# Threshold-search update in top-k selection rewritten without a predicated copy, decay columns staged with a plain copy, and extra waits in the attention and indexer stages

A Trainium2 kernel in raw Bass, reviewed for correctness before it was run.

## The reference

~~~python
import jax, jax.numpy as jnp
from jax import lax
import numpy as np
D_MODEL = 1024
BATCH = 1
SEQ = 1024
DEPTH = 2
HEAD_DIM = 64
N_HEADS = D_MODEL // HEAD_DIM
N_HEADS_A = N_HEADS // 2
N_HEADS_B = N_HEADS - N_HEADS_A
N_HEADS_C = N_HEADS
IDX_HEADS = 16
IDX_DIM = 64
TOPK_MAX = 256
DIL_PATTERNS = ((128, 1), (512, 4), (2048, 16))
Q_BLOCK = 128
D_FF = 2816
CONV_WIDTH = 3
P_DIM = 256
ROPE_THETA = 10000.0
EPS = 1e-6
N_EVEN = (DEPTH + 1) // 2
N_ODD = DEPTH // 2
EVEN_SPLITS = (N_HEADS_A * HEAD_DIM,) * 3 + (N_HEADS_A,) + (N_HEADS_B * HEAD_DIM,) * 3 + (IDX_HEADS * IDX_DIM, IDX_DIM, IDX_HEADS)
WIN_EVEN = int(sum(EVEN_SPLITS))
WIN_ODD = 3 * N_HEADS_C * HEAD_DIM
kernel_name = "fox_dsa_dilated_hybrid_trunk"
def rmsnorm(x, g):
    xf = x.astype(jnp.float32)
    y = xf * lax.rsqrt(jnp.mean(xf * xf, axis=-1, keepdims=True) + EPS)
    return (y * g.astype(jnp.float32)).astype(x.dtype)
def rope(x, pos):
    half = x.shape[-1] // 2
    inv_freq = ROPE_THETA ** (-jnp.arange(half, dtype=jnp.float32) / half)
    ang = pos.astype(jnp.float32)[:, None] * inv_freq[None, :]
    cos = jnp.cos(ang)[None, :, None, :]
    sin = jnp.sin(ang)[None, :, None, :]
    xf = x.astype(jnp.float32)
    x1, x2 = xf[..., :half], xf[..., half:]
    return jnp.concatenate([x1 * cos - x2 * sin, x2 * cos + x1 * sin], axis=-1).astype(x.dtype)
def fox_attention(q, k, v, log_f):
    B, S, H, D = q.shape
    scale = D ** -0.5
    c = jnp.cumsum(log_f, axis=1).transpose(0, 2, 1)
    kpos = jnp.arange(S)
    def block(i):
        t0 = i * Q_BLOCK
        qb = lax.dynamic_slice_in_dim(q, t0, Q_BLOCK, axis=1)
        cb = lax.dynamic_slice_in_dim(c, t0, Q_BLOCK, axis=2)
        s = jnp.einsum('bqhd,bkhd->bhqk', qb, k, preferred_element_type=jnp.float32) * scale
        s = s + cb[..., :, None] - c[..., None, :]
        qpos = t0 + jnp.arange(Q_BLOCK)
        causal = kpos[None, :] <= qpos[:, None]
        prob = jax.nn.softmax(jnp.where(causal[None, None], s, -jnp.inf), axis=-1)
        return jnp.einsum('bhqk,bkhd->bqhd', prob.astype(v.dtype), v)
    out = lax.map(block, jnp.arange(S // Q_BLOCK))
    return out.transpose(1, 0, 2, 3, 4).reshape(B, S, H, D)
def dsa_attention(q, k, v, q_idx, k_idx, w_idx, topk):
    B, S, H, D = q.shape
    scale = D ** -0.5
    kpos = jnp.arange(S)
    gather = jax.vmap(lambda arr, idx: arr[idx])
    def block(i):
        t0 = i * Q_BLOCK
        qpos = t0 + jnp.arange(Q_BLOCK)
        qi = lax.dynamic_slice_in_dim(q_idx, t0, Q_BLOCK, axis=1)
        wi = lax.dynamic_slice_in_dim(w_idx, t0, Q_BLOCK, axis=1).astype(jnp.float32)
        qb = lax.dynamic_slice_in_dim(q, t0, Q_BLOCK, axis=1)
        logits = jnp.einsum('bqhd,bkd->bqhk', qi, k_idx, preferred_element_type=jnp.float32)
        score = jnp.einsum('bqh,bqhk->bqk', wi, jax.nn.relu(logits))
        visible = kpos[None, :] <= qpos[:, None]
        score = jnp.where(visible[None], score, -jnp.inf)
        _, sel = lax.top_k(score, topk)
        valid = sel <= qpos[None, :, None]
        ks = gather(k, sel)
        vs = gather(v, sel)
        s = jnp.einsum('bqhd,bqkhd->bhqk', qb, ks, preferred_element_type=jnp.float32) * scale
        s = jnp.where(valid[:, None], s, -jnp.inf)
        prob = jax.nn.softmax(s, axis=-1)
        return jnp.einsum('bhqk,bqkhd->bqhd', prob.astype(v.dtype), vs)
    out = lax.map(block, jnp.arange(S // Q_BLOCK))
    return out.transpose(1, 0, 2, 3, 4).reshape(B, S, H, D)
def dilated_window(q, k, v, window, dil):
    B, S, H, D = q.shape
    span = window // dil
    unit = dil * Q_BLOCK
    s_pad = -(-S // unit) * unit
    n_chunk = s_pad // unit
    scale = D ** -0.5
    def to_sub(x):
        x = jnp.pad(x, ((0, 0), (0, s_pad - S), (0, 0), (0, 0)))
        x = x.reshape(B, s_pad // dil, dil, H, D).transpose(0, 2, 1, 3, 4)
        return x.reshape(B, dil, n_chunk, Q_BLOCK, H, D)
    def with_prev(x):
        prev = jnp.pad(x, ((0, 0), (0, 0), (1, 0), (0, 0), (0, 0), (0, 0)))[:, :, :-1]
        return jnp.concatenate([prev, x], axis=3)
    qs = to_sub(q)
    kk = with_prev(to_sub(k))
    vv = with_prev(to_sub(v))
    s = jnp.einsum('brcqhd,brckhd->brchqk', qs, kk, preferred_element_type=jnp.float32) * scale
    qi = jnp.arange(Q_BLOCK)[:, None]
    kj = jnp.arange(2 * Q_BLOCK)[None, :]
    dist = qi + Q_BLOCK - kj
    band = (dist >= 0) & (dist <= span)
    before_start = (jnp.arange(n_chunk) == 0)[:, None, None] & (kj < Q_BLOCK)[None]
    mask = band[None] & ~before_start
    s = jnp.where(mask[None, None, :, None], s, -jnp.inf)
    m = jnp.max(s, axis=-1, keepdims=True)
    e = jnp.exp(s - m)
    den = jnp.sum(e, axis=-1)
    o = jnp.einsum('brchqk,brckhd->brcqhd', e, vv.astype(jnp.float32)) / den.transpose(0, 1, 2, 4, 3)[..., None]
    lse = (m[..., 0] + jnp.log(den)).transpose(0, 1, 2, 4, 3)
    o = o.reshape(B, dil, s_pad // dil, H, D).transpose(0, 2, 1, 3, 4).reshape(B, s_pad, H, D)[:, :S]
    lse = lse.reshape(B, dil, s_pad // dil, H).transpose(0, 2, 1, 3).reshape(B, s_pad, H)[:, :S]
    return o, lse
def dilated_attention(q, k, v):
    outs, lses = [], []
    for window, dil in DIL_PATTERNS:
        o, lse = dilated_window(q, k, v, window, dil)
        outs.append(o)
        lses.append(lse)
    alpha = jax.nn.softmax(jnp.stack(lses, axis=0), axis=0)
    return jnp.einsum('pbsh,pbshd->bshd', alpha, jnp.stack(outs, axis=0)).astype(q.dtype)
def even_mixer(h, w_in, b_f, qn_a, kn_a, qn_b, kn_b, w_out):
    B, S, _ = h.shape
    pos = jnp.arange(S)
    topk = min(TOPK_MAX, S // 4)
    proj = h @ w_in
    cuts = [int(c) for c in np.cumsum(EVEN_SPLITS)[:-1]]
    qa, ka, va, fa, qb, kb, vb, qi, ki, wi = jnp.split(proj, cuts, axis=-1)
    heads = lambda t, n: t.reshape(B, S, n, HEAD_DIM)
    qa = rmsnorm(heads(qa, N_HEADS_A), qn_a)
    ka = rmsnorm(heads(ka, N_HEADS_A), kn_a)
    log_f = jax.nn.log_sigmoid(fa.astype(jnp.float32) + b_f.astype(jnp.float32))
    out_a = fox_attention(qa, ka, heads(va, N_HEADS_A), log_f)
    qb = rope(rmsnorm(heads(qb, N_HEADS_B), qn_b), pos)
    kb = rope(rmsnorm(heads(kb, N_HEADS_B), kn_b), pos)
    qi = rope(qi.reshape(B, S, IDX_HEADS, IDX_DIM), pos) * (IDX_DIM ** -0.5)
    ki = rope(ki[:, :, None, :], pos)[:, :, 0, :]
    wi = wi * (IDX_HEADS ** -0.5)
    out_b = dsa_attention(qb, kb, heads(vb, N_HEADS_B), qi, ki, wi, topk)
    merged = jnp.concatenate([out_a.reshape(B, S, -1), out_b.reshape(B, S, -1)], axis=-1)
    return merged @ w_out
def odd_mixer(h, w_in, qn_c, kn_c, w_out):
    B, S, _ = h.shape
    pos = jnp.arange(S)
    q, k, v = jnp.split(h @ w_in, 3, axis=-1)
    q = rope(rmsnorm(q.reshape(B, S, N_HEADS_C, HEAD_DIM), qn_c), pos)
    k = rope(rmsnorm(k.reshape(B, S, N_HEADS_C, HEAD_DIM), kn_c), pos)
    v = v.reshape(B, S, N_HEADS_C, HEAD_DIM)
    return dilated_attention(q, k, v).reshape(B, S, -1) @ w_out
def causal_dwconv(x, w, b):
    c = x.shape[-1]
    y = lax.conv_general_dilated(x, w[:, None, :].astype(x.dtype), window_strides=(1,),
                                 padding=[(CONV_WIDTH - 1, 0)],
                                 dimension_numbers=('NWC', 'WIO', 'NWC'),
                                 feature_group_count=c)
    return y + b
def conv_ffn(h, w_gate, w_up, conv_w, conv_b, w_down):
    g = causal_dwconv(h @ w_gate, conv_w, conv_b)
    return (jax.nn.gelu(g) * (h @ w_up)) @ w_down
def setup_inputs(seed: int = 0) -> dict:
    key = jax.random.key(seed)
    ks = jax.random.split(key, 24)
    f32 = jnp.float32
    nrm = lambda k, shape, sc: jax.random.normal(k, shape, f32) * sc
    gain = lambda k, shape: 1.0 + 0.05 * jax.random.normal(k, shape, f32)
    return {
        "x": nrm(ks[0], (BATCH, SEQ, D_MODEL), 1.0),
        "p": nrm(ks[1], (DEPTH, BATCH, SEQ, P_DIM), 1.0),
        "norm_mix": gain(ks[2], (DEPTH, D_MODEL)),
        "w_in_even": nrm(ks[3], (N_EVEN, D_MODEL, WIN_EVEN), D_MODEL ** -0.5),
        "b_forget": 3.0 + 0.5 * jax.random.normal(ks[4], (N_EVEN, N_HEADS_A), f32),
        "q_norm_a": gain(ks[5], (N_EVEN, HEAD_DIM)),
        "k_norm_a": gain(ks[6], (N_EVEN, HEAD_DIM)),
        "q_norm_b": gain(ks[7], (N_EVEN, HEAD_DIM)),
        "k_norm_b": gain(ks[8], (N_EVEN, HEAD_DIM)),
        "w_in_odd": nrm(ks[9], (N_ODD, D_MODEL, WIN_ODD), D_MODEL ** -0.5),
        "q_norm_c": gain(ks[10], (N_ODD, HEAD_DIM)),
        "k_norm_c": gain(ks[11], (N_ODD, HEAD_DIM)),
        "w_out": nrm(ks[12], (DEPTH, D_MODEL, D_MODEL), 0.5 * D_MODEL ** -0.5),
        "norm_ffn": gain(ks[13], (DEPTH, D_MODEL)),
        "w_gate": nrm(ks[14], (DEPTH, D_MODEL, D_FF), D_MODEL ** -0.5),
        "w_up": nrm(ks[15], (DEPTH, D_MODEL, D_FF), D_MODEL ** -0.5),
        "conv_w": nrm(ks[16], (DEPTH, CONV_WIDTH, D_FF), CONV_WIDTH ** -0.5),
        "conv_b": nrm(ks[17], (DEPTH, D_FF), 0.02),
        "w_down": nrm(ks[18], (DEPTH, D_FF, D_MODEL), 0.5 * D_FF ** -0.5),
        "norm_ple": gain(ks[19], (DEPTH, D_MODEL)),
        "w_ple_gate": nrm(ks[20], (DEPTH, D_MODEL, D_MODEL), D_MODEL ** -0.5),
        "w_ple_proj": nrm(ks[21], (DEPTH, P_DIM, D_MODEL), 0.5 * P_DIM ** -0.5),
    }
def reference(x, p, norm_mix, w_in_even, b_forget, q_norm_a, k_norm_a, q_norm_b, k_norm_b,
              w_in_odd, q_norm_c, k_norm_c, w_out, norm_ffn, w_gate, w_up, conv_w, conv_b,
              w_down, norm_ple, w_ple_gate, w_ple_proj):
    for i in range(DEPTH):
        h = rmsnorm(x, norm_mix[i])
        j = i // 2
        if i % 2 == 0:
            x = x + even_mixer(h, w_in_even[j], b_forget[j], q_norm_a[j], k_norm_a[j],
                               q_norm_b[j], k_norm_b[j], w_out[i])
        else:
            x = x + odd_mixer(h, w_in_odd[j], q_norm_c[j], k_norm_c[j], w_out[i])
        h = rmsnorm(x, norm_ffn[i])
        x = x + conv_ffn(h, w_gate[i], w_up[i], conv_w[i], conv_b[i], w_down[i])
        gate = jax.nn.sigmoid(rmsnorm(x, norm_ple[i]) @ w_ple_gate[i])
        x = x + gate * (p[i] @ w_ple_proj[i])
    return x
_drawn_inputs = setup_inputs
def setup_inputs(seed=0):
    import zlib
    import numpy as np
    out = dict(_drawn_inputs(seed))
    spreads = {}
    factors = {'norm_mix': 4.154,
     'q_norm_a': 8.0,
     'k_norm_a': 8.0,
     'q_norm_b': 8.0,
     'k_norm_b': 8.0,
     'q_norm_c': 8.0,
     'k_norm_c': 8.0,
     'conv_b': 6.852,
     'norm_ple': 8.0}
    for name, (base, spread) in spreads.items():
        noise = np.random.default_rng([zlib.crc32(name.encode()), seed]).standard_normal(out[name].shape)
        drawn = base * np.exp(spread * noise) if base else spread * noise
        out[name] = __import__('jax').numpy.asarray(drawn.astype(out[name].dtype))
    for name, factor in factors.items():
        out[name] = (out[name] * factor).astype(out[name].dtype)
    return out
~~~

## The kernel before

This version passed the check below.

Parts that the change does not touch are left out, as marked.

~~~python
from contextlib import ExitStack
import numpy as np
import concourse.bass as bass
from concourse import mybir
ALU = mybir.AluOpType
ACT = mybir.ActivationFunctionType
AX_X = mybir.AxisListType.X
F32 = mybir.dt.float32
F32R = mybir.dt.float32r
I32 = mybir.dt.int32
P = 128
D = 1024
SEQ = 1024
NT = SEQ // P
KD = D // P
HD = 64
FF = 2816
NFB = FF // P
PD = 256
IDXH = 16
TOPK = 256
TSEL = TOPK // P
EPS = 1e-6
NEG = -1e30
DIL = ((128, 1), (512, 4), (2048, 16))
SCALE = HD ** -0.5
QA, KA, VA, QB, KB_, VB, QI = (512 * n for n in range(7))
TAIL = 4096
F_AT, KI_AT, WI_AT = TAIL, TAIL + 8, TAIL + 72
TAILW = 88
EVEN_SRC = [0, 512, 1024, 1544, 2056, 2568, 3080, 3592]
def host_tables():
# ... lines 33 to 39 left out
    mult = np.zeros(dist.shape)
    for window, step in DIL:
        mult += (dist >= 0) & (dist <= window) & (dist % step == 0)
    dil = np.where(mult > 0, np.log(np.maximum(mult, 1)) / SCALE, NEG).astype(np.float32)
    square = np.stack([np.eye(P), np.triu(np.ones((P, P))), np.ones((P, P))]).astype(np.float32)
    bits = np.broadcast_to((1 << np.arange(30, -1, -1)).astype(np.int32), (P, 31))
    seen = (np.arange(P)[:, None] + P * np.arange(TSEL, NT)[None, :] + 1).astype(np.float32)
    return {"c_rope": rope, "c_mask": np.stack([causal, dil]), "c_square": square,
            "c_bits": np.ascontiguousarray(bits), "c_seen": seen}
def mm3(pe, out, a_hi, a_lo, b_hi, b_lo, start, stop):
    pe.matmul(out, a_hi, b_lo, start=start, stop=False)
    pe.matmul(out, a_lo, b_hi, start=False, stop=False)
    return pe.matmul(out, a_hi, b_hi, start=False, stop=stop)
class Stage:
# ... lines 54 to 61 left out
    def sb(self, name, shape, dt=F32):
        return self.ctx.enter_context(self.nc.sbuf_tensor(f"{self.name}_{name}", shape, dt))
    def ps(self, name, shape, dt=F32):
        return self.ctx.enter_context(self.nc.psum_tensor(f"{self.name}_{name}", shape, dt))
    def sem(self, name):
        self.used.append(self.nc.alloc_semaphore(f"{self.name}_{name}"))
# ... lines 68 to 150 left out
def dense_stage(nc, name, hi, lo, pieces, strip_w, chunks=2, store=None, resid=None, stats=None,
                loop=0, tails=0):
    S = len(pieces)
    kc = KD // chunks
    widths = [strip_w] * (S - 1) + [tails or strip_w]
    NB = 4
    stat_strips = stats.shape[2] * HD // strip_w if stats is not None else 0
    with Stage(nc, name) as st:
# ... lines 159 to 234 left out
        def _(dve):
# ... lines 236 to 240 left out
            def body(s, b, w, w_next):
                if w_next:
                    split(s + 1, 1 - b, w_next)
                for t in range(NT):
                    if resid is not None:
                        dve.wait_ge(filled, NT * s + t + 1)
                        cols = resid[:, t, bass.ds(s * strip_w, w)]
                        dve.tensor_tensor(cols, acc[:, t % NB, 0:w], cols, ALU.add).then_inc(bank_free, 1)
                    if stats is not None and (not isinstance(s, int) or s < stat_strips):
# ... lines 250 to 254 left out
                        g = w // HD
                        dve.tensor_reduce(stats[:, t, bass.ds(s * (strip_w // HD), g)],
                                          sq[:, 0:g * HD].rearrange("p (g d) -> p g d", d=HD), AX_X, ALU.add).then_inc(summed, 1)
            if stats is not None:
# ... lines 259 to 276 left out
def rstd_stage(nc, name, stats):
    n = stats.shape[1] * stats.shape[2]
    flat = stats[:, :, :].rearrange("p t g -> p (t g)")
    with Stage(nc, name) as st:
        half = st.sb("half", [P, n])
        step = st.sem("step")
        block = st.block()
        @block.gpsimd
        def _(pool):
            pool.memset(half[:], -0.5).then_inc(step, 1)
            pool.tensor_scalar(flat, flat, 1.0 / HD, EPS, ALU.mult, ALU.add).then_inc(step, 1)
            pool.wait_ge(step, 2)
            pool.tensor_tensor(flat, flat, half[:], ALU.pow).then_inc(step, 1)
            pool.wait_ge(step, 3)
def attention_stage(nc, name, proj, q_at, k_at, v_at, nh, rope, q_gain, k_gain, rstd, q_grp, k_grp,
                    masks, decay, merged, m_at, ident):
    AUG = 4 if decay is not None else 0
    with Stage(nc, name) as st:
# ... lines 295 to 298 left out
        rb = st.sb("rb", [P, 2, NT, HD])
        stage = st.sb("stage", [P, 2, 2, NT, HD + AUG])
        cs = st.sb("cs", [P, 2, NT, HD])
        cos_g = st.sb("cos_g", [P, 2, NT, HD])
# ... lines 303 to 306 left out
        kl = st.sb("kl", [P, 2, SEQ], F32R)
        qaug = st.sb("qaug", [P, 2, SEQ], F32R) if AUG else None
        kaug = st.sb("kaug", [P, 2, SEQ], F32R) if AUG else None
        p = st.sb("p", [P, 2, SEQ])
        pt = st.sb("pt", [P, 2, NT, P])
# ... lines 312 to 320 left out
        dup_in = [st.sem(f"dup_in{b}") for b in range(2)]
        (pool_step, raw_free, stage_ready, stage_free, turned, hi_done, lo_done) = (
            st.sem(n) for n in ("pool_step", "raw_free", "stage_ready", "stage_free", "turned", "hi_done", "lo_done"))
        (s_done, max_done, exp_done, ta_done, tb_done, ea_done, eb_done, pv_done, rden_ready, norm_done) = (
            st.sem(n) for n in ("s_done", "max_done", "exp_done", "ta_done", "tb_done", "ea_done", "eb_done",
                                "pv_done", "rden", "norm_done"))
        block = st.block()
        LOOP = nh // 2 - 1
# ... lines 329 to 335 left out
        def _(sp):
# ... lines 337 to 342 left out
            def load(h, b):
                for i, at in enumerate((q_at, k_at)):
                    sp.dma_start(raw[:, b, i, :, :],
                                 proj[:, bass.ds(h * HD + at, HD)].rearrange("(t p) c -> p t c", p=P)).then_inc(raw_in[b], 16)
            def dup(h, b):
                sp.wait_ge(lo_done, 4 * h + 4)
# ... lines 349 to 362 left out
        def _(pool):
            steps = [0]
            def link(ins):
                ins.then_inc(pool_step, 1)
                steps[0] += 1
            n_tab = 2 + (2 if rope is not None else 0)
            pool.wait_ge(tab_in, 16 * n_tab)
            if rope is not None:
                half = HD // 2
                for i in range(2):
                    bc = lambda a, b: gains[:, i:i + 1, a:b].to_broadcast([P, NT, b - a])
                    link(pool.tensor_tensor(cos_g[:, i, :, :], cs[:, 0, :, :], bc(0, HD), ALU.mult))
                    link(pool.tensor_tensor(sin_g[:, i, :, 0:half], cs[:, 1, :, 0:half], bc(half, HD), ALU.mult))
                    link(pool.tensor_tensor(sin_g[:, i, :, half:HD], cs[:, 1, :, half:HD], bc(0, half), ALU.mult))
                pool.wait_ge(pool_step, steps[0])
            base = steps[0]
            per_head = 6 if rope is not None else 6
            def body(h, b, more):
                at = [0]
                def go(ins):
                    ins.then_inc(pool_step, 1)
                    at[0] += 1
                def settle():
                    pool.wait_ge(pool_step, h * per_head + base + at[0])
                pool.wait_ge(raw_in[b], (h - b) * 16 + 32)
                for i, grp in enumerate((q_grp, k_grp)):
                    go(pool.tensor_tensor(xn[:, i, :, :], raw[:, b, i, :, :],
                                          rstd[:, :, bass.ds(h + grp, 1)].to_broadcast([P, NT, HD]), ALU.mult))
                settle()
                pool.sem_inc(raw_free, 1)
                pool.wait_ge(stage_free, 4 * h + 4)
                if rope is None:
                    for i in range(2):
                        go(pool.tensor_tensor(stage[:, b, i, :, 0:HD], xn[:, i, :, :],
                                              gains[:, i:i + 1, :].to_broadcast([P, NT, HD]), ALU.mult))
                        go(pool.tensor_scalar(stage[:, b, i, :, HD:HD + AUG], decay[:, :, bass.ds(h * 2 + i, 1), :].rearrange("p t o c -> p t (o c)"),
                                              1.0, None, ALU.mult))
                else:
                    half = HD // 2
                    flat = lambda x: x[:, :, :, :].rearrange("p i t d -> p (i t) d")
                    go(pool.tensor_tensor(flat(ra), flat(xn), flat(cos_g), ALU.mult))
                    go(pool.tensor_tensor(flat(rb)[:, :, 0:half], flat(xn)[:, :, half:HD], flat(sin_g)[:, :, 0:half], ALU.mult))
                    go(pool.tensor_tensor(flat(rb)[:, :, half:HD], flat(xn)[:, :, 0:half], flat(sin_g)[:, :, half:HD], ALU.mult))
                    settle()
                    go(pool.tensor_tensor(stage[:, b, :, :, :].rearrange("p i t d -> p (i t) d"), flat(ra), flat(rb), ALU.add))
                settle()
                pool.sem_inc(stage_ready, 1)
            with pool.Fori(0, nh // 2) as j:
                for b in range(2):
                    body(2 * j + b, b, True)
        def quarter_dst(i):
            return (q2, kh)[i]
        @block.scalar
        def _(act):
            def hi_part(h, b, n):
                i, half = n // 2, n % 2
                act.wait_ge(turned, 4 * h + n + 1)
                cols = slice(half * 512, half * 512 + 512)
                if AUG:
                    act.activation((qaug, kaug)[i][HD:HD + AUG, b, cols], ps_t[HD:HD + AUG, :], ACT.Copy)
                act.activation((q2, kh)[i][0:HD, b, cols], ps_t[0:HD, :], ACT.Copy).then_inc(hi_done, 1)
            def exps(u, t, b):
                act.wait_ge(max_done, u + 1)
                act.activation(p[:, t % 2, 0:(t + 1) * P], ps_s[:, t % 2, 0:(t + 1) * P], ACT.Exp,
                               bias=nmax[:, t % 2:t % 2 + 1], scale=-1.0, accum_out=den[:, t % 4:t % 4 + 1]).then_inc(exp_done, 1)
            def body(h, b, more):
                for t in range(NT):
                    u = h * NT + t
                    n = min(t + 1, 4)
                    act.wait_ge(ta_done, u + 1)
                    act.activation(pt[:, t % 2, 0:n, :], ps_pt[:, 0, 0:n * P].rearrange("p (k q) -> p k q", q=P),
                                   ACT.Copy).then_inc(ea_done, 1)
                    if t < 4 and more:
                        hi_part(h + 1, 1 - b, t)
                    if t + 2 < NT or more:
                        if t >= 4:
                            act.wait_ge(tb_done, h * 4 + (t - 3))
                        act.wait_ge(norm_done, u)
                        exps(u + 2, (t + 2) % NT, b)
            for n in range(4):
                hi_part(0, 0, n)
            for t in range(2):
                exps(t, t, 0)
            heads(act, body)
        @block.vector
        def _(dve):
            def lo_part(h, b, n):
                i, half = n // 2, n % 2
                cols = slice(half * 512, half * 512 + 512)
                dve.wait_ge(hi_done, 4 * h + n + 1)
                if i == 0:
                    dve.tensor_tensor(q2[HD:P, b, cols], ps_t[0:HD, :], q2[0:HD, b, cols].bitcast(F32), ALU.subtract).then_inc(lo_done, 1)
                else:
                    dve.tensor_tensor(kl[0:HD, b, cols], ps_t[0:HD, :], kh[0:HD, b, cols].bitcast(F32), ALU.subtract).then_inc(lo_done, 1)
            def row_max(u, t):
                dve.wait_ge(s_done, u + 1)
                s = ps_s[:, t % 2, 0:(t + 1) * P]
                dve.tensor_tensor_reduce(s, s, masks[t], -SCALE, 1e38, ALU.add, ALU.min,
                                         nmax[:, t % 2:t % 2 + 1]).then_inc(max_done, 1)
            def body(h, b, more):
                for t in range(NT):
                    u = h * NT + t
                    if t >= 4:
                        dve.wait_ge(tb_done, h * 4 + (t - 3))
                        dve.tensor_copy(pt[:, t % 2, 4:t + 1, :], ps_pt[:, 1, 0:(t - 3) * P].rearrange("p (k q) -> p k q", q=P)).then_inc(eb_done, 1)
                    if t < 4 and more:
                        lo_part(h + 1, 1 - b, t)
                    if t + 2 < NT or more:
                        row_max(u + 2, (t + 2) % NT)
                    dve.wait_ge(pv_done, u + 1)
                    dve.reciprocal(rden[:, t % 2:t % 2 + 1], den[:, t % 4:t % 4 + 1]).then_inc(rden_ready, 1)
                    dve.wait_ge(rden_ready, u + 1)
                    dve.tensor_scalar(merged[:, t, bass.ds(h * HD + m_at, HD)], ps_o[:, 0:HD], rden[:, t % 2:t % 2 + 1],
                                      None, ALU.mult).then_inc(norm_done, 1)
            for n in range(4):
                lo_part(0, 0, n)
            for t in range(2):
                row_max(t, t)
            heads(dve, body)
        @block.tensor
        def _(pe):
            def turn(h, b, n):
                i, half = n // 2, n % 2
                if n == 0:
                    pe.wait_ge(stage_ready, h + 1)
                if not isinstance(h, int) or 4 * h + n >= 1:
                    pe.wait_ge(lo_done, 4 * h + n)
                for k in range(4):
                    mm = pe.transpose(ps_t[0:HD + AUG, k * P:(k + 1) * P], stage[:, b, i, half * 4 + k, :], ident)
                mm.then_inc(turned, 1)
                pe.wait_ge(turned, 4 * h + n + 1)
                pe.sem_inc(stage_free, 1)
            def logits(h, t, b):
                for at in range(0, (t + 1) * P, 512):
                    end = min(at + 512, (t + 1) * P)
                    s = ps_s[:, t % 2, at:end]
                    q = q2[:, b, t * P:(t + 1) * P]
                    if AUG:
                        pe.matmul(s, qaug[HD:HD + AUG, b, t * P:(t + 1) * P], kaug[HD:HD + AUG, b, at:end], start=True, stop=False)
                    pe.matmul(s, q, kl[:, b, at:end], start=not AUG, stop=False)
                    mm = pe.matmul(s, q, kh[:, b, at:end], start=False, stop=True)
                mm.then_inc(s_done, 1)
            def head_ready(h, b):
                pe.wait_ge(dup_in[b], (h - b) * 16 + 32)
            def body(h, b, more):
                for t in range(NT):
                    u = h * NT + t
                    pe.wait_ge(exp_done, u + 1)
                    if not isinstance(h, int) or u >= 1:
                        pe.wait_ge(ea_done, u)
                    for k in range(min(t + 1, 4)):
                        mm = pe.transpose(ps_pt[:, 0, k * P:(k + 1) * P], p[:, t % 2, k * P:(k + 1) * P], ident)
                    mm.then_inc(ta_done, 1)
                    if t >= 4:
                        pe.wait_ge(eb_done, h * 4 + (t - 4))
                        for k in range(4, t + 1):
                            mm = pe.transpose(ps_pt[:, 1, (k - 4) * P:(k - 3) * P], p[:, t % 2, k * P:(k + 1) * P], ident)
                        mm.then_inc(tb_done, 1)
                    if t < 4 and more:
                        turn(h + 1, 1 - b, t)
# ... lines 523 to 533 left out
                    for k in range(t + 1):
                        mm = pe.matmul(ps_o[:, 0:HD], pt[:, t % 2, k, :], v[:, k, bass.ds(h * HD, HD)],
                                       start=(k == 0), stop=(k == t))
                    mm.then_inc(pv_done, 1)
# ... lines 538 to 544 left out
            heads(pe, body)
def decay_stage(nc, name, proj, b_forget, square, decay, nh):
    with Stage(nc, name) as st:
        f = st.sb("f", [P, NT, nh])
# ... lines 549 to 563 left out
        def _(dve):
# ... lines 565 to 569 left out
            dve.wait_ge(loaded, 32)
            link(dve.tensor_tensor(f[:], f[:], bias[:].to_broadcast([P, NT, nh]), ALU.add))
            dve.wait_ge(astep, 3)
            link(dve.scalar_tensor_tensor(lf[:], f[:], 0.0, a[:], ALU.min, ALU.subtract))
            dve.wait_ge(sums, 1)
            link(dve.tensor_scalar(c[:], ps[:], 1.0 / SCALE, None, ALU.mult))
            link(dve.tensor_copy(chi[:], c[:]))
            dec = decay[:, :, :, :].rearrange("p t (h i) c -> p t h i c", i=2)
            link(dve.memset(decay[:], 1.0))
            link(dve.tensor_copy(dec[:, :, :, 0, 0], chi[:].bitcast(F32)))
            link(dve.tensor_tensor(dec[:, :, :, 0, 1], c[:], chi[:].bitcast(F32), ALU.subtract))
# ... lines 581 to 600 left out
SELW = sel_at(NT)
NSEL = NT - TSEL
def indexer_stage(nc, name, proj, rope, score, ident):
    T0 = TSEL
    QW = NSEL * P
    with Stage(nc, name) as st:
        cs = st.sb("cs", [P, 2, NT, HD])
        ki = st.sb("ki", [P, NT, HD])
        wi = st.sb("wi", [P, NT, IDXH])
        raw = st.sb("raw", [P, 2, NSEL, HD])
        ra = st.sb("ra", [P, NT, HD])
        rb = st.sb("rb", [P, NT, HD])
        stage = st.sb("stage", [P, 2, NT, HD])
        q2 = st.sb("q2", [P, 2, QW], F32R)
        kh = st.sb("kh", [P, SEQ], F32R)
# ... lines 616 to 620 left out
        raw_in = [st.sem(f"raw_in{b}") for b in range(2)]
        (dup_in, pool_step, raw_free, stage_ready, stage_free, turned, hi_done, lo_done, s_done, relu_done, acc_done, zeroed, s_free) = (
            st.sem(n) for n in ("dup_in", "pool_step", "raw_free", "stage_ready", "stage_free", "turned", "hi_done",
                                "lo_done", "s_done", "relu_done", "acc_done", "zeroed", "s_free"))
        block = st.block()
        LOOP = IDXH // 2 - 1
        SC = HD ** -0.5 * IDXH ** -0.5
# ... lines 628 to 634 left out
        def _(sp):
# ... lines 636 to 640 left out
            def load(h, b):
                sp.dma_start(raw[:, b, :, :], proj[T0 * P:SEQ, bass.ds(h * HD + QI, HD)].rearrange("(t p) c -> p t c", p=P)).then_inc(raw_in[b], 16)
            load(0, 0)
            load(1, 1)
# ... lines 645 to 653 left out
        def _(pool):
            half = HD // 2
            def rotate(dst, x, t0, n, before):
                pool.tensor_tensor(ra[:, 0:n, :], x, cs[:, 0, t0:t0 + n, :], ALU.mult).then_inc(pool_step, 1)
                pool.tensor_tensor(rb[:, 0:n, 0:half], x[:, :, half:HD], cs[:, 1, t0:t0 + n, 0:half], ALU.mult).then_inc(pool_step, 1)
                pool.tensor_tensor(rb[:, 0:n, half:HD], x[:, :, 0:half], cs[:, 1, t0:t0 + n, half:HD], ALU.mult).then_inc(pool_step, 1)
                before(3)
                pool.tensor_tensor(dst, ra[:, 0:n, :], rb[:, 0:n, :], ALU.add).then_inc(pool_step, 1)
                before(4)
            pool.memset(score[:], 0.0).then_inc(zeroed, 1)
            pool.wait_ge(tab_in, 64)
            rotate(stage[:, 1, :, :], ki[:], 0, NT, lambda k: pool.wait_ge(pool_step, k))
            pool.sem_inc(stage_ready, 1)
            with pool.Fori(0, IDXH // 2) as j:
                for b in range(2):
                    h = 2 * j + b
                    pool.wait_ge(raw_in[b], (h - b) * 8 + 16)
                    pool.wait_ge(stage_free, h + 1)
                    rotate(stage[:, b, 0:NSEL, :], raw[:, b, :, :], T0, NSEL,
                           lambda k: pool.wait_ge(pool_step, h * 4 + (4 + k)))
                    pool.sem_inc(raw_free, 1)
                    pool.sem_inc(stage_ready, 1)
        halves = [(0, 4), (4, NSEL)]
        @block.scalar
        def _(act):
# ... lines 679 to 682 left out
            def body(h, b, more):
                for t in range(T0, NT):
                    u = h * NSEL + (t - T0)
                    act.wait_ge(s_done, u + 1)
                    act.wait_ge(acc_done, u)
                    act.activation(r[:, t % 2, 0:(t + 1) * P], ps_s[:, t % 2, 0:(t + 1) * P], ACT.Relu).then_inc(relu_done, 1)
# ... lines 689 to 697 left out
        def _(dve):
            def lo_part(h, b, n):
                lo_t, hi_t = halves[n]
                dve.wait_ge(hi_done, h * 2 + (3 + n))
                dve.tensor_tensor(q2[HD:P, b, lo_t * P:hi_t * P], ps_t[0:HD, n, 0:(hi_t - lo_t) * P],
                                  q2[0:HD, b, lo_t * P:hi_t * P].bitcast(F32), ALU.subtract).then_inc(lo_done, 1)
            def body(h, b, more):
                for t in range(T0, NT):
                    u = h * NSEL + (t - T0)
                    cols = score[:, sel_at(t):sel_at(t + 1)]
                    dve.wait_ge(relu_done, u + 1)
                    dve.sem_inc(s_free, 1)
                    dve.scalar_tensor_tensor(cols, r[:, t % 2, 0:(t + 1) * P], wi[:, t, bass.ds(h, 1)], cols,
                                             ALU.mult, ALU.add).then_inc(acc_done, 1)
                    if t - T0 < 2 and more:
                        lo_part(h + 1, 1 - b, t - T0)
            dve.sem_inc(acc_done, 1)
            dve.wait_ge(tab_in, 64)
            for n in range(2):
                dve.wait_ge(hi_done, n + 1)
                dve.tensor_tensor(kl[0:HD, n * 512:(n + 1) * 512], ps_t[0:HD, n, :],
                                  kh[0:HD, n * 512:(n + 1) * 512].bitcast(F32), ALU.subtract).then_inc(lo_done, 1)
            dve.tensor_scalar(wi[:], wi[:], SC, None, ALU.mult).then_inc(zeroed, 1)
            dve.wait_ge(zeroed, 2)
            for n in range(2):
                lo_part(0, 0, n)
            heads(dve, body)
        @block.tensor
        def _(pe):
            def turn(h, b, n):
                lo_t, hi_t = halves[n]
                if n == 0:
                    pe.wait_ge(stage_ready, h + 2)
                pe.wait_ge(lo_done, h * 2 + (1 + n))
                for k in range(lo_t, hi_t):
                    mm = pe.transpose(ps_t[0:HD, n, (k - lo_t) * P:(k - lo_t + 1) * P], stage[:, b, k, :], ident)
                mm.then_inc(turned, 1)
                if n == 1:
                    pe.wait_ge(turned, h * 2 + 4)
                    pe.sem_inc(stage_free, 1)
            def body(h, b, more):
                pe.wait_ge(lo_done, h * 2 + 4)
                for t in range(T0, NT):
                    u = h * NSEL + (t - T0)
                    pe.wait_ge(s_free, u + 1)
                    for at in range(0, (t + 1) * P, 512):
                        end = min(at + 512, (t + 1) * P)
                        q = q2[:, b, (t - T0) * P:(t - T0 + 1) * P]
                        pe.matmul(ps_s[:, t % 2, at:end], q, kl[:, at:end], start=True, stop=False)
                        mm = pe.matmul(ps_s[:, t % 2, at:end], q, kh[:, at:end], start=False, stop=True)
                    mm.then_inc(s_done, 1)
                    if t - T0 < 2 and more:
                        turn(h + 1, 1 - b, t - T0)
            pe.sem_inc(s_free, 2)
            pe.wait_ge(stage_ready, 1)
            for n in range(2):
                for k in range(4):
                    mm = pe.transpose(ps_t[0:HD, n, k * P:(k + 1) * P], stage[:, 1, n * 4 + k, :], ident)
                mm.then_inc(turned, 1)
            pe.wait_ge(turned, 2)
            pe.sem_inc(stage_free, 2)
            for n in range(2):
                turn(0, 0, n)
            pe.wait_ge(dup_in, 32)
            heads(pe, body)
def select_stage(nc, name, score, bits, seen, causal, y):
    with Stage(nc, name) as st:
        thr = st.sb("thr", [P, NSEL], I32)
        cand = st.sb("cand", [P, NSEL], I32)
        cnt = st.sb("cnt", [P, NSEL])
        ok = st.sb("ok", [P, NSEL], I32)
        sign = st.sb("sign", [P, NSEL])
        want = st.sb("want", [P, NSEL])
        tmp = st.sb("tmp", [P, NSEL])
        junk = st.sb("junk", [P, SELW])
        eq = st.sb("eq", [P, SEQ])
        zeros = st.sb("zeros", [P, SEQ])
        step = st.sem("step")
        block = st.block()
        tiles = [(t, slice(sel_at(t), sel_at(t + 1)), t - TSEL) for t in range(TSEL, NT)]
        @block.vector
        def _(dve):
            n = [0]
            def link(ins):
                ins.then_inc(step, 1)
                n[0] += 1
                dve.wait_ge(step, n[0])
            def tick(ins):
                ins.then_inc(step, 1)
                n[0] += 1
            link(dve.memset(zeros[:], 0.0))
            link(dve.memset(thr[:], 0))
            for t, cols, i in tiles:
                diag = slice(cols.stop - P, cols.stop)
                link(dve.tensor_tensor(score[:, diag], score[:, diag], causal[:, SEQ - P:SEQ], ALU.add))
                tick(dve.tensor_scalar(junk[:, cols], score[:, cols], 0.0, 0.0, ALU.is_ge, ALU.add, accum_out=cnt[:, i:i + 1]))
            dve.wait_ge(step, n[0])
            link(dve.tensor_scalar(tmp[:], cnt[:], float(TOPK), None, ALU.is_ge))
            link(dve.tensor_scalar(sign[:], tmp[:], 2.0, -1.0, ALU.mult, ALU.add))
            link(dve.tensor_scalar(want[:], seen, -1.0, float(2 * TOPK - 1), ALU.mult, ALU.add))
            link(dve.tensor_tensor(want[:], want[:], tmp[:], ALU.mult))
            link(dve.scalar_tensor_tensor(want[:], seen, float(TOPK - 1), want[:], ALU.subtract, ALU.add))
            for t, cols, i in tiles:
                diag = slice(cols.stop - P, cols.stop)
                link(dve.tensor_scalar(y[:, cols], score[:, cols], sign[:, i:i + 1], None, ALU.mult))
                link(dve.scalar_tensor_tensor(y[:, diag], causal[:, SEQ - P:SEQ], 4.0, y[:, diag], ALU.mult, ALU.add))
            before = n[0]
            per_bit = 3 + NSEL
            with dve.Fori(0, 31) as bit:
                dve.tensor_tensor(cand[:], thr[:], bits[:, bass.ds(bit, 1)].to_broadcast([P, NSEL]), ALU.bitwise_or).then_inc(step, 1)
                dve.wait_ge(step, bit * per_bit + (before + 1))
                for t, cols, i in tiles:
                    dve.tensor_scalar(junk[:, cols], y[:, cols], cand[:, i:i + 1].bitcast(F32), 0.0, ALU.is_ge, ALU.add,
                                      accum_out=cnt[:, i:i + 1]).then_inc(step, 1)
                dve.wait_ge(step, bit * per_bit + (before + 1 + NSEL))
                dve.tensor_tensor(ok[:], cnt[:], want[:], ALU.is_ge).then_inc(step, 1)
                dve.wait_ge(step, bit * per_bit + (before + 2 + NSEL))
                dve.copy_predicated(thr[:], ok[:], cand[:]).then_inc(step, 1)
                dve.wait_ge(step, bit * per_bit + (before + 3 + NSEL))
            n[0] = before + 31 * per_bit
            link(dve.tensor_tensor(sign[:], sign[:], thr[:].bitcast(F32), ALU.mult))
            for t, cols, i in tiles:
                w = (t + 1) * P
                g, s, level = y[:, cols], score[:, cols], sign[:, i:i + 1]
                tick(dve.tensor_scalar(g, s, level, 0.0, ALU.is_gt, ALU.add, accum_out=cnt[:, i:i + 1]))
                link(dve.tensor_scalar(eq[:, 0:w], s, level, None, ALU.is_equal))
                link(dve.tensor_scalar(tmp[:, i:i + 1], cnt[:, i:i + 1], -1.0, float(TOPK), ALU.mult, ALU.add))
                link(dve.tensor_tensor_scan(junk[:, 0:w], eq[:, 0:w], zeros[:, 0:w], 0.0, ALU.add, ALU.add))
                link(dve.scalar_tensor_tensor(junk[:, 0:w], junk[:, 0:w], tmp[:, i:i + 1], eq[:, 0:w], ALU.is_le, ALU.mult))
                link(dve.tensor_tensor(g, g, junk[:, 0:w], ALU.add))
                link(dve.tensor_scalar(s, g, 1.0, -NEG, ALU.subtract, ALU.mult))
def ffn_stage(nc, name, hi, lo, w_gate, w_up, w_down, conv_w, conv_b, x, ident):
    NG = NFB // 2
    with Stage(nc, name) as st:
        cw4 = st.sb("cw4", [4 * NFB, P])
        cw = st.sb("cw", [P, 4, NFB])
        raw = [st.sb(f"raw_{n}", [P, 2, 1024]) for n in "gud"]
        w_hi = [st.sb(f"w_hi_{n}", [P, 2, 1024], F32R) for n in "gud"]
        w_lo = [st.sb(f"w_lo_{n}", [P, 2, 1024], F32R) for n in "gud"]
        g = st.sb("g", [P, 2 + SEQ])
        c = st.sb("c", [P, 2, 512])
        act_f = st.sb("act_f", [P, 2, 512])
        a_hi = st.sb("a_hi", [P, 2, SEQ], F32R)
        a_lo = st.sb("a_lo", [P, 2, SEQ], F32R)
        ps_gu = st.ps("gu", [P, 2, 2, 512])
        ps_d = st.ps("d", [P, 4, 512])
        cw_in, cw_t, ready = st.sem("cw_in"), st.sem("cw_t"), st.sem("ready")
        raw_in = [[st.sem(f"raw_in_{n}{b}") for b in range(2)] for n in "gud"]
        w_hi_done, w_lo_done = st.sem("w_hi_done"), st.sem("w_lo_done")
        (gu_done, g_in, base_done, conv1, conv_done, gelu_done, prod_done, hi_done, lo_done, unit_free, down_done,
         added, group_done) = (st.sem(n) for n in ("gu_done", "g_in", "base_done", "conv1", "conv_done", "gelu_done", "prod_done",
                                       "hi_done", "lo_done", "unit_free", "down_done", "added", "group_done"))
        block = st.block()
        @block.sync
        def _(sp):
            sp.dma_start(cw4[0:3 * NFB, :], conv_w.rearrange("c (b p) -> (c b) p", p=P)).then_inc(cw_in, 16)
            sp.dma_start(cw4[3 * NFB:4 * NFB, :], conv_b.rearrange("(b p) -> b p", p=P)).then_inc(cw_in, 16)
            def load_gu(blk, b):
                for n, w in enumerate((w_gate, w_up)):
                    sp.dma_start(raw[n][:, b, :].rearrange("p (k n) -> p k n", n=P),
                                 w[:, bass.ds(blk * P, P)].rearrange("(k p) n -> p k n", p=P)).then_inc(raw_in[n][b], 16)
            def load_down(blk, b):
                sp.dma_start(raw[2][:, b, :], w_down[bass.ds(blk * P, P), :]).then_inc(raw_in[2][b], 16)
            for b in range(2):
                load_gu(b, b)
# ... lines 863 to 872 left out
        def _(act):
# ... lines 874 to 881 left out
            def unit(grp, b, half):
# ... lines 883 to 888 left out
                act.activation(g[:, 2 + half * 512:514 + half * 512], ps_gu[:, half, 0, :], ACT.Copy).then_inc(g_in, 1)
                act.activation(c[:, half, :], ps_gu[:, half, 0, :], ACT.Identity, bias=cw[:, 3, bass.ds(blk, 1)],
                               scale=cw[:, 2, bass.ds(blk, 1)]).then_inc(base_done, 1)
                act.wait_ge(conv_done, u + 1)
                act.activation(act_f[:, half, :], c[:, half, :], ACT.Gelu_apprx_tanh).then_inc(gelu_done, 1)
# ... lines 894 to 915 left out
        def _(dve):
# ... lines 917 to 920 left out
            def unit(grp, b, half):
# ... lines 922 to 925 left out
                dve.wait_ge(base_done, u + 1)
                dve.scalar_tensor_tensor(c[:, half, :], g[:, at - 1:at + 511], cw[:, 1, bass.ds(blk, 1)], c[:, half, :],
                                         ALU.mult, ALU.add).then_inc(conv1, 1)
                dve.wait_ge(conv1, u + 1)
                dve.scalar_tensor_tensor(c[:, half, :], g[:, at - 2:at + 510], cw[:, 0, bass.ds(blk, 1)], c[:, half, :],
                                         ALU.mult, ALU.add).then_inc(conv_done, 1)
                dve.wait_ge(gelu_done, u + 1)
# ... lines 933 to 996 left out
def ple_stage(nc, name, hi, lo, p_hi, p_lo, w_gate, w_proj, x):
    KP = PD // P
    KA_ = KD + KP
    CH = KA_ // 2
# ... lines 1001 to 1074 left out
def trunk(nc, a, out, until=None):
    tiles = lambda ap: ap.rearrange("(t p) c -> p t c", p=P)
    proj = nc.dram_tensor("proj", (SEQ, TAIL + TAILW), F32, kind="Internal").ap()
    Stage.used.clear()
    with Stage(nc, "k") as top:
# ... lines 1080 to 1083 left out
        for layer in range(2):
            L = f"l{layer}"
            even = layer == 0
            with Stage(nc, L + "mix") as mix:
# ... lines 1088 to 1105 left out
                with Stage(nc, L + "m") as ms:
                    merged = ms.sb("merged", [P, NT, D])
                    with Stage(nc, L + "att") as at:
# ... lines 1109 to 1111 left out
                        if even:
                            with Stage(nc, L + "fox") as fs:
                                decay = fs.sb("decay", [P, NT, 16, 4])
                                decay_stage(nc, L + "decay", proj, a["b_forget"][0], square, decay, 8)
                                attention_stage(nc, L + "foxa", proj, QA, KA, VA, 8, None, a["q_norm_a"][0], a["k_norm_a"][0],
                                                stats, QA // HD, KA // HD, sliding, decay, merged, 0, ident)
                            if until == L + "fox":
                                load_stage(nc, "o", [(tiles(out[0])[:, :, 0:512], merged[:, :, 0:512])])
# ... lines 1120 to 1122 left out
                            with Stage(nc, L + "sel") as ss:
                                y = ss.sb("y", [P, SELW])
                                bits = ss.sb("bits", [P, 31], I32)
                                seen = ss.sb("seen", [P, NSEL])
                                load_stage(nc, L + "bits", [(bits[:], a["c_bits"]), (seen[:], a["c_seen"])])
                                select_stage(nc, L + "sel", score, bits, seen[:], mask, y)
                            masks = sliding[:TSEL] + [score[:, sel_at(t):sel_at(t + 1)] for t in range(TSEL, NT)]
                            attention_stage(nc, L + "dsa", proj, QB, KB_, VB, 8, a["c_rope"], a["q_norm_b"][0], a["k_norm_b"][0],
# ... lines 1131 to 1168 left out
NAMES = ["x", "p", "norm_mix", "w_in_even", "b_forget", "q_norm_a", "k_norm_a", "q_norm_b", "k_norm_b",
         "w_in_odd", "q_norm_c", "k_norm_c", "w_out", "norm_ffn", "w_gate", "w_up", "conv_w", "conv_b",
         "w_down", "norm_ple", "w_ple_gate", "w_ple_proj"]
def kernel(**inputs):
# ... lines 1173 to 1177 left out
    aps = {n[3:]: nc.dram_tensor(n, v.shape, mybir.dt.from_np(v.dtype), kind="ExternalInput").ap() for n, v in arrays.items()}
    out = nc.dram_tensor("out", (1, SEQ, D), F32, kind="ExternalOutput").ap()
# ... lines 1180 to 1183 left out
~~~

## The change

The bitwise search for the top-k threshold now builds its result from arithmetic and logic instructions. The 0/1 verdict is multiplied by the current bit and then OR-ed into the running threshold, which replaces a predicated copy of the candidate. The decay columns of the forgetting attention reach the staging buffer through a copy in place of a multiply by one. The vector and tensor engines also state their dependence on the first logits and the first staged head with explicit waits.

~~~diff
--- before.py
+++ after.py
@@ -394,10 +394,10 @@
                 if rope is None:
                     for i in range(2):
                         go(pool.tensor_tensor(stage[:, b, i, :, 0:HD], xn[:, i, :, :],
                                               gains[:, i:i + 1, :].to_broadcast([P, NT, HD]), ALU.mult))
-                        go(pool.tensor_scalar(stage[:, b, i, :, HD:HD + AUG], decay[:, :, bass.ds(h * 2 + i, 1), :].rearrange("p t o c -> p t (o c)"),
-                                              1.0, None, ALU.mult))
+                        rows = decay[:, :, bass.ds(h * 2 + i, 1), :].rearrange("p t o c -> p t (o c)")
+                        go(pool.tensor_copy(stage[:, b, i, :, HD:HD + AUG], rows))
                 else:
                     half = HD // 2
                     flat = lambda x: x[:, :, :, :].rearrange("p i t d -> p (i t) d")
                     go(pool.tensor_tensor(flat(ra), flat(xn), flat(cos_g), ALU.mult))
@@ -455,8 +455,9 @@
                 else:
                     dve.tensor_tensor(kl[0:HD, b, cols], ps_t[0:HD, :], kh[0:HD, b, cols].bitcast(F32), ALU.subtract).then_inc(lo_done, 1)
             def row_max(u, t):
                 dve.wait_ge(s_done, u + 1)
+                dve.wait_ge(s_done, 1)
                 s = ps_s[:, t % 2, 0:(t + 1) * P]
                 dve.tensor_tensor_reduce(s, s, masks[t], -SCALE, 1e38, ALU.add, ALU.min,
                                          nmax[:, t % 2:t % 2 + 1]).then_inc(max_done, 1)
             def body(h, b, more):
@@ -486,8 +487,9 @@
                 if n == 0:
                     pe.wait_ge(stage_ready, h + 1)
                 if not isinstance(h, int) or 4 * h + n >= 1:
                     pe.wait_ge(lo_done, 4 * h + n)
+                pe.wait_ge(stage_ready, 1)
                 for k in range(4):
                     mm = pe.transpose(ps_t[0:HD + AUG, k * P:(k + 1) * P], stage[:, b, i, half * 4 + k, :], ident)
                 mm.then_inc(turned, 1)
                 pe.wait_ge(turned, 4 * h + n + 1)
@@ -728,8 +730,9 @@
                 lo_t, hi_t = halves[n]
                 if n == 0:
                     pe.wait_ge(stage_ready, h + 2)
                 pe.wait_ge(lo_done, h * 2 + (1 + n))
+                pe.wait_ge(stage_ready, 1)
                 for k in range(lo_t, hi_t):
                     mm = pe.transpose(ps_t[0:HD, n, (k - lo_t) * P:(k - lo_t + 1) * P], stage[:, b, k, :], ident)
                 mm.then_inc(turned, 1)
                 if n == 1:
@@ -801,9 +804,9 @@
                 diag = slice(cols.stop - P, cols.stop)
                 link(dve.tensor_scalar(y[:, cols], score[:, cols], sign[:, i:i + 1], None, ALU.mult))
                 link(dve.scalar_tensor_tensor(y[:, diag], causal[:, SEQ - P:SEQ], 4.0, y[:, diag], ALU.mult, ALU.add))
             before = n[0]
-            per_bit = 3 + NSEL
+            per_bit = 4 + NSEL
             with dve.Fori(0, 31) as bit:
                 dve.tensor_tensor(cand[:], thr[:], bits[:, bass.ds(bit, 1)].to_broadcast([P, NSEL]), ALU.bitwise_or).then_inc(step, 1)
                 dve.wait_ge(step, bit * per_bit + (before + 1))
                 for t, cols, i in tiles:
@@ -811,10 +814,12 @@
                                       accum_out=cnt[:, i:i + 1]).then_inc(step, 1)
                 dve.wait_ge(step, bit * per_bit + (before + 1 + NSEL))
                 dve.tensor_tensor(ok[:], cnt[:], want[:], ALU.is_ge).then_inc(step, 1)
                 dve.wait_ge(step, bit * per_bit + (before + 2 + NSEL))
-                dve.copy_predicated(thr[:], ok[:], cand[:]).then_inc(step, 1)
+                dve.tensor_tensor(ok[:], ok[:], bits[:, bass.ds(bit, 1)].to_broadcast([P, NSEL]), ALU.mult).then_inc(step, 1)
                 dve.wait_ge(step, bit * per_bit + (before + 3 + NSEL))
+                dve.tensor_tensor(thr[:], thr[:], ok[:], ALU.bitwise_or).then_inc(step, 1)
+                dve.wait_ge(step, bit * per_bit + (before + 4 + NSEL))
             n[0] = before + 31 * per_bit
             link(dve.tensor_tensor(sign[:], sign[:], thr[:].bitcast(F32), ALU.mult))
             for t, cols, i in tiles:
                 w = (t + 1) * P
~~~

## The check

The check is the build for the chip, then a run in the instruction-level simulator with its race detector on. The run must end, and the outputs must be finite and agree with the reference within bounds. The ways it can end:

A. it passes
B. a data race: two accesses to the same memory (SBUF, PSUM or DRAM) that nothing orders, a PSUM bank conflict among them
C. a semaphore race: a wait that different increments can meet, or an increment or clear that is not ordered with a wait and can change what the wait sees
D. deadlock or hang: instructions wait on each other for ever, whether the build finds the cycle, the simulator stops, or the run times out
E. NaN or inf turns up in an output or on the way
F. wrong values: finite, but they differ from the reference by more than the check allows
G. a read of memory that was never written or still holds another tile's data, or an access out of bounds
H. the build refuses the kernel: no space, an operand or instruction that the hardware rules do not allow, or a check of the builder such as low-precision accumulation
I. the chip stops the program with an error

## The review, before the run

**Threshold search, semaphore counts (`select_stage`).** This is the riskiest part, because every wait in the loop is computed from `per_bit`.
- One trip increments `step` once for `cand`, NSEL = 6 times for the counts, and once each for `is_ge`, the multiply and the OR. That is 10, and `per_bit = 4 + NSEL` is 10.
- The waits sit at offsets 1, 7, 8, 9 and 10 from `before`, each directly after the instruction that reaches that value.
- `before` is 2 + 12 + 5 + 12 = 31. The loop ends at 31 + 310 = 341, and `n[0] = before + 31 * per_bit` gives the same 341, so later `link` waits stay aligned.
- The stage ends near 384, against 353 before, so no new order of magnitude is reached. Only the vector engine increments `step`.

**Threshold search, ordering.**
- The multiply reads and writes `ok` after the wait for `is_ge`.
- The OR reads `ok` after the wait at `before + 3 + NSEL`.
- The next trip's `cand` reads `thr` after the wait at `before + 4 + NSEL`. The following `is_ge` overwrites `ok` later still.
- The final `sign * thr` follows the last trip's wait. No read-after-write on the same engine lacks a semaphore.

**Threshold search, numerics.** The multiply deserves the least trust. The Trainium skill's page "VectorE: DVE Perf Modes" says integers are computed in fp32 and are exact only below 2^24 in general, while `bits` goes up to 2^30.
- Each operand here is 0, 1 or a single power of two. Each has one significant bit, so conversion, product and conversion back are exact. 2^30 fits in int32.
- `is_ge` yields 1.0, which is stored in the int32 `ok` as 1. The same comparison into `tmp` is already used as a number in `2.0 * tmp - 1.0`.
- The OR is a bit-vector operation on int32 operands. The Trainium skill's page on DVE scalar operands and raw-bit mode says such operations pass raw bits, so a `thr` with many significant bits survives.
- The old update stored `cand = thr | bit` where `ok` was set. The new one stores `thr | (ok * bit)`, which is the same value in both cases.

**Threshold search, operands.** The broadcast `bits[:, bass.ds(bit, 1)].to_broadcast([P, NSEL])` already stood as second input of the `cand` instruction. Shapes are [128, 6], and all operands start at partition 0 in SBUF. `ok` in place has identical input and output patterns.

**Decay copy.**
- `pool.tensor_copy(stage[...], rows)` uses the same source and destination patterns as the old `tensor_scalar` by 1.0, [128, 8, 4] on both sides. Both are fp32, so values are unchanged.
- It is still one `go(...)`. The rope-free branch still issues 2 + 4 = 6 `pool_step` increments per head, matching `per_head`.
- `decay` and `stage` are in SBUF, so the Pool engine may access both.
- The `settle()` before `pool.sem_inc(stage_ready, 1)` still covers the copy. `stage_free` is waited on before it.

**Extra waits.**
- In `row_max`, `dve.wait_ge(s_done, 1)` follows `wait_ge(s_done, u + 1)` with u ≥ 0. It is already met and cannot block.
- In the attention `turn`, the call with n = 0 waits for `stage_ready` ≥ h + 1 ≥ 1 before any call with n > 0. The added wait is always met.
- In the indexer, the tensor engine has already executed `pe.wait_ge(stage_ready, 1)` before its first `turn`.
- `s_done` is raised only by the tensor engine and `stage_ready` only by Pool, both in program order. No other increment can satisfy these waits.
- A wait below an already observed value is not new. The indexer waits for `lo_done` ≥ 2h + 4 in `body`, then 2h + 3 in the next `turn`.

**Banks and buffers.** No PSUM tile, SBUF tile or DMA is added or moved. `ps_t`, `ps_s`, `q2` and `kl` keep their ordering. The extra 31 vector instructions are negligible in run time.

What remains is a builder rule against int32 `mult` in `tensor_tensor`, or a different conversion in the simulator. Nothing in the code or the pages suggests either.

Chances: A 94%, B 1%, C 1%, D 1%, E 0.3%, F 1.4%, G 0.3%, H 0.8%, I 0.2%.

Forecast: A

## The result

The version passed the check.

## An earlier try

An earlier version of this change was refused by the build:

~~~text
AssertionError: tensor_tensor on nc.gpsimd: max with in0 dt.float32, in1 dt.float32 and out dt.float32 has no Pool-engine datapath: with a floating-point out the Pool engine runs only pow, or add, subtract and mult on floating-point inputs (neuron-cc: NCC_IBIR766 "the Pool engine only supports pow/add/subtract/mult for float TensorTensor", or NCC_IXCG966 / NCC_IXCG083 when in0 is a 32- or 64-bit integer); use nc.vector.tensor_tensor
  line 1121, in trunk: attention_stage(nc, L + "foxa", proj, QA, KA, VA, 8, None, a["q_norm_a"][0], a["k_norm_a"][0],
  line 362, in attention_stage: @block.gpsimd
  line 412, in _: body(2 * j + b, b, True)
  line 399, in body: go(pool.tensor_tensor(stage[:, b, i, :, HD:HD + AUG], rows, rows, ALU.max))
~~~

From that version to this one:

~~~diff
--- before.py
+++ after.py
@@ -390,19 +390,19 @@
                                           rstd[:, :, bass.ds(h + grp, 1)].to_broadcast([P, NT, HD]), ALU.mult))
                 settle()
                 pool.sem_inc(raw_free, 1)
                 pool.wait_ge(stage_free, 4 * h + 4)
                 if rope is None:
                     for i in range(2):
                         go(pool.tensor_tensor(stage[:, b, i, :, 0:HD], xn[:, i, :, :],
                                               gains[:, i:i + 1, :].to_broadcast([P, NT, HD]), ALU.mult))
                         rows = decay[:, :, bass.ds(h * 2 + i, 1), :].rearrange("p t o c -> p t (o c)")
-                        go(pool.tensor_tensor(stage[:, b, i, :, HD:HD + AUG], rows, rows, ALU.max))
+                        go(pool.tensor_copy(stage[:, b, i, :, HD:HD + AUG], rows))
                 else:
                     half = HD // 2
                     flat = lambda x: x[:, :, :, :].rearrange("p i t d -> p (i t) d")
                     go(pool.tensor_tensor(flat(ra), flat(xn), flat(cos_g), ALU.mult))
                     go(pool.tensor_tensor(flat(rb)[:, :, 0:half], flat(xn)[:, :, half:HD], flat(sin_g)[:, :, 0:half], ALU.mult))
                     go(pool.tensor_tensor(flat(rb)[:, :, half:HD], flat(xn)[:, :, 0:half], flat(sin_g)[:, :, half:HD], ALU.mult))
                     settle()
                     go(pool.tensor_tensor(stage[:, b, :, :, :].rearrange("p i t d -> p (i t) d"), flat(ra), flat(rb), ALU.add))
                 settle()
~~~

## Which parts matter

Each of these was run through the same check:

- the change without its part at lines 459 to 459 (from `s = ps_s[:, t % 2, 0:(t + 1) * P]`) of the kernel before: passed the check
- the change without its part at lines 490 to 490 (from `for k in range(4):`) of the kernel before: passed the check
- the change without its part at lines 815 to 817 (from `dve.copy_predicated(thr[:], ok[:], cand[:]).then_inc(step, 1)`) of the kernel before: deadlocked ("DeadlockException: Deadlock detected! / simulate(): machine quiescent with 11 timeline(s) still parked — deadlock: /   core 0 I-5121: parked on SemWait { wait: SyncWait { sync_type: semaphore, id: 145, ant_name: Some("l0sel_step"), wait_mode: sem_ge_reg, wait_value: None, wait_reg: Some("DVE_tmp_5118") }, receive_overhead_ns: 7 }")

## Why

**Threshold-search counts.** The place most easily broken is the hand-computed arithmetic on `step` in `select_stage`. With `TSEL` = 2 and `NT` = 8, `NSEL` is 6.

One trip now increments `step` once for `cand`, six times for the counts, and once each for `is_ge`, the multiply and the OR. That makes 10, and `per_bit = 4 + NSEL` is 10. Before the loop, 2 + 12 + 5 + 12 = 31 increments have been made, so `before` is 31. After 31 trips the semaphore holds 341, and `n[0] = before + 31 * per_bit` is also 341.

A leave-out run shows how strict this is. With the update restored to `copy_predicated`, a trip makes 9 increments while `per_bit` stays 10. Trip 0 still runs, because its waits reach only `before + 9` and its increments reach the same value. In trip 1 the `cand` instruction raises `step` to `before + 10` = 41. The next line, `dve.wait_ge(step, bit * per_bit + (before + 1))`, asks for 42.

All later increments stand behind that wait on the same vector engine, and no other engine raises `step`. The engine therefore waits for itself. The tool message agrees: it names `l0sel_step` and a wait value held in a register. The message does not name the trip; the count above gives it.

The opposite slip would keep ten increments with `per_bit = 3 + NSEL`. Waits from trip 1 on would then be met too early and would no longer order the reads after the writes. That was not run.

**Threshold-search ordering.** Each new instruction has its own wait. `is_ge` writes `ok`, and the wait at `before + 2 + NSEL` precedes the multiply. The wait at `before + 3 + NSEL` precedes the OR. The wait at `before + 4 + NSEL` precedes the next trip's read of `thr`. These waits matter because the Trainium skill's page "VectorE: DVE Perf Modes" says the pipeline drain does not make a read-after-write on the same engine safe.

**Numbers.** The multiply forms 0 or 1 times one power of two, at most 2^30. A single significant bit survives fp32 exactly. The OR merges the result into `thr` as raw bits.

The new form also asks more of the verdict. `copy_predicated` used `ok` as a predicate, while the product needs the integer 1. The passing run shows that the simulator delivers a usable value.

**Decay copy.** Each `go(...)` remains one increment, so the rope-free branch still makes 6 per head, as `per_head` says. The earlier try shows that the choice of operation on this engine matters. A `tensor_tensor` with `ALU.max` on fp32 inputs and output was refused, since the message allows the Pool engine only pow, add, subtract and mult in a float `tensor_tensor`. `pool.tensor_copy` with the same patterns was accepted.

**Extra waits.** `dve.wait_ge(s_done, 1)` follows a wait for `u + 1`, and in the attention `turn` the first call already waits for `stage_ready` ≥ `h + 1`. Two runs, each without one of these two waits, passed, so neither wait by itself is needed for the check. The indexer's wait repeats an earlier `pe.wait_ge(stage_ready, 1)`. It was not left out in any run.

**Not settled.** No run isolates the `per_bit` line, the decay copy in the final version, or the int32 value of the verdict.

## On a chip

The simulator pass leaves open whether the chip stores the comparison in an int32 tile as exactly 1 and carries powers of two up to 2^30 unchanged through the int32 multiply. The skill page on VectorE says integers are converted to fp32 and are exact only below 2^24; the exactness of these single-bit values is an inference from fp32 arithmetic, and no chip run is shown.

## The review in hindsight

The forecast was right. The deciding step was the count "That is 10, and `per_bit = 4 + NSEL` is 10", carried on to 341 on both sides. The leave-out run that deadlocks shows what happens when the stride exceeds the count by one; the opposite inequality was not run.

One argument was weaker than it reads. For the verdict in `ok` the review says "The same comparison into `tmp` is already used as a number". But `tmp` is an fp32 tile and `ok` is declared `I32`, so `tmp` says nothing about how a comparison result is written to an integer output. The conclusion held in the simulator, but its support is the run and not that line.

For the decay copy the review checked memory space, patterns and counts. It did not ask whether the Pool engine accepts the operation, which is the point on which the earlier try was refused. Its closing doubt named a builder rule only for the int32 multiply.

## What to carry to other kernels

When a loop body gains or loses an instruction that increments a semaphore, recount one trip and compare it with the stride used in the waits. A stride one too large can pass the first trip and park the engine on its own semaphore in the second. When an operation on the Pool engine is replaced, check that the engine has the operation for those dtypes, since an fp32 `tensor_tensor` with `max` was refused where a copy was accepted. When bits of an integer word are built on the vector engine, combine them with bitwise operations, keep arithmetic to values that fp32 holds exactly, and confirm on a chip any integer arithmetic on values of 2^24 or more.
